# A change to a kernel

A Trainium2 kernel in Tile for eight cores. Each change is traced through the code before it is run; then its result is given, and at the end why.

## The inputs

From the reference program:

~~~python
D_MODEL = 1024
BATCH = 1
SEQ = 512
DEPTH = 2
N_META = 16
BLOCK_Q = 128
MIX_WIDTH = D_MODEL // 2
V_HEAD_DIM = 64
MLA_HEADS = MIX_WIDTH // V_HEAD_DIM
QK_NOPE_DIM = 64
QK_ROPE_DIM = 32
QK_HEAD_DIM = QK_NOPE_DIM + QK_ROPE_DIM
Q_LORA_RANK = 3 * D_MODEL // 8
KV_LORA_RANK = D_MODEL // 4
ROPE_BASE = 10000.0
CONV_WIDTH = MIX_WIDTH
CONV_K = 3
S5_WIDTH = MIX_WIDTH
S5_GROUP = 16
S5_GROUPS = S5_WIDTH // S5_GROUP
S5_STATE = 64
N_BRANCH = 3
D_FF = 128 * ((8 * D_MODEL // 3 + 127) // 128)
ALPHA = (2.0 * DEPTH) ** 0.25
BETA = (8.0 * DEPTH) ** -0.25
LN_EPS = 1e-5
RMS_EPS = 1e-6
IN_SPLITS = (Q_LORA_RANK, KV_LORA_RANK, QK_ROPE_DIM, CONV_WIDTH, CONV_WIDTH, CONV_WIDTH, S5_WIDTH, N_BRANCH * D_MODEL)
D_IN = sum(IN_SPLITS)
kernel_name = "hybrid_mla_shortconv_s5_deepnorm_macaron"
~~~

The reference program's inputs, by name, type and shape, before any split over the cores:

~~~text
x: bfloat16 [1, 512, 1024]
meta: bfloat16 [16, 1024]
ffn1_w_gate: bfloat16 [2, 1024, 2816]
ffn1_w_up: bfloat16 [2, 1024, 2816]
ffn1_w_down: bfloat16 [2, 2816, 1024]
ln1_g: bfloat16 [2, 1024]
ln1_b: bfloat16 [2, 1024]
w_in: bfloat16 [2, 1024, 5792]
mla_q_norm_g: bfloat16 [2, 384]
mla_w_uq: bfloat16 [2, 384, 768]
mla_kv_norm_g: bfloat16 [2, 256]
mla_w_ukv: bfloat16 [2, 256, 1024]
mla_w_o: bfloat16 [2, 512, 1024]
conv_w: bfloat16 [2, 3, 512]
conv_b: bfloat16 [2, 512]
conv_w_out: bfloat16 [2, 512, 1024]
s5_a_re: bfloat16 [2, 32, 64]
s5_a_im: bfloat16 [2, 32, 64]
s5_log_dt: bfloat16 [2, 32]
s5_b_re: bfloat16 [2, 32, 64, 16]
s5_b_im: bfloat16 [2, 32, 64, 16]
s5_c_re: bfloat16 [2, 32, 16, 64]
s5_c_im: bfloat16 [2, 32, 16, 64]
s5_d: bfloat16 [2, 32, 16]
s5_w_glu: bfloat16 [2, 512, 512]
s5_b_glu: bfloat16 [2, 512]
s5_w_out: bfloat16 [2, 512, 1024]
w_o: bfloat16 [2, 1024, 1024]
ln2_g: bfloat16 [2, 1024]
ln2_b: bfloat16 [2, 1024]
ffn2_w_gate: bfloat16 [2, 1024, 2816]
ffn2_w_up: bfloat16 [2, 1024, 2816]
ffn2_w_down: bfloat16 [2, 2816, 1024]
ln3_g: bfloat16 [2, 1024]
ln3_b: bfloat16 [2, 1024]
~~~

## The kernel

This version passes the check below. Parts that the changes do not touch are left out, as marked.

~~~python
import math
import numpy as np
import ml_dtypes
from concourse import mybir
import concourse.bass as bass
G = [list(range(8))]
ACT = mybir.ActivationFunctionType
OP = mybir.AluOpType
BF = mybir.dt.bfloat16
F32 = mybir.dt.float32
I32 = mybir.dt.int32
T, H, S, NT, F = 528, 264, 8, 33, 8
QB = 88
ALPHA = math.sqrt(2.0)
PI = math.pi
TURN = 6.283185
MAGIC = 1.5 * 2.0 ** 23
def input_shard_spec():
    a = ("core_a", "core_b", "hbm")
    col = (None, None, a)
    row = (None, a, None)
    return {
# ... lines 23 to 33 left out
    pos = np.arange(T, dtype=np.float32)
# ... lines 35 to 43 left out
    dup = np.zeros((128, 128), np.float32)
# ... lines 45 to 50 left out
    ident = np.eye(128, dtype=np.float32)
# ... lines 52 to 62 left out
    return ident.astype(b), cst.astype(b), np.concatenate([tq, dup, ident], axis=1), tk
def kernel(tc, ins, outs):
    nc = tc.nc
    V, A, P, PE, SP = nc.vector, nc.scalar, nc.gpsimd, nc.tensor, nc.sync
    from contextlib import ExitStack
    es = ExitStack()
    with es:
# ... lines 70 to 72 left out
        xp = es.enter_context(tc.sbuf_pool(name="xp", bufs=2))
        sp = es.enter_context(tc.sbuf_pool(name="sp", bufs=2))
        pp = es.enter_context(tc.psum_pool(name="pp", bufs=3))
        ps1 = es.enter_context(tc.psum_pool(name="ps1", bufs=2))
        def pair():
            return pp.tile([128, 2, 512], F32, name="pair", tag="pair")
        def single(shape=(128, 512), dt=F32):
            return ps1.tile(list(shape), dt, name="single", tag="single")
        k_id, k_cst, k_f32, k_tk = _consts()
        ident = cp.tile([128, 128], BF, name="ident")[:]
        SP.dma_start(out=ident, in_=nc.inline_tensor(k_id, name="kident")[:, :])
        cst = cp.tile([128, 128 + QB + 2], BF, name="cst")
        sel, mask, selr = cst[:, 0:128], cst[:, 128:128 + QB], cst[:, 128 + QB:130 + QB]
        tqd = cp.tile([128, T + 256], F32, name="tqd")
        tq, dup, identf = tqd[:, 0:T], tqd[:, T:T + 128], tqd[:, T + 128:T + 256]
        tkc = cp.tile([32, T], F32, name="tkc")
        m8 = [cp.tile([128, 8, H], BF, name="m8%d" % h) for h in range(2)]
        xg = [[cp.tile([128, 8, H], BF, name="xg%d%d" % (h, i)) for i in range(2)] for h in range(2)]
        rv = [cp.tile([128, 8, H], BF, name="rv%d" % h) for h in range(2)]
        cg = [cp.tile([128, 6, H], BF, name="cg%d" % h) for h in range(2)]
        eb = [cp.tile([128, 16, H], BF, name="eb%d" % h) for h in range(2)]
# ... lines 94 to 103 left out
        def nxt():
            nsem[0] += 1
            return cc.sems[nsem[0] - 1]
        def reduce_scatter(h, i):
            s = nxt()
            inc = cc.remote_dma_broadcast_einops(rv[h][:], m8[h][:], remote_sem=s,
                                                 rearrange="R p S f -> S p R f")
            cc.wait_inc(s, inc, acquire=[rv[h][:]])
        def gather(dst, src, pat, **sizes):
            s = nxt()
            inc = cc.remote_dma_broadcast_einops(dst, src, remote_sem=s, repeat=pat, sizes=sizes or None)
            cc.wait_inc(s, inc, acquire=[dst])
        def tmp2(tag):
            t = sp.tile([128, 2, 2, H], BF, name="t" + tag, tag=tag, bufs=1)
            return t[:].rearrange("p a b t -> p (a b t)")
        def tmp3(tag):
            t = sp.tile([128, 3, H], F32, name="t" + tag, tag=tag, bufs=1)
            return t[:].rearrange("p a t -> p (a t)").bitcast(BF)[:, 0:1024]
# ... lines 122 to 125 left out
        xr = [x05, mv[0][:, 0:1024],
              tmp3("gt1"), mv[1][:, 0:1024], mv[1][:, 1024:2048], x05[32:40]]
        def load_block(i):
            t0, n, r = blocks[i]
            src = ins["meta"][:, :] if r is None else ins["x"][0, r:r + n, :]
            SP.dma_start(out=xr[i][0:n, :], in_=src)
# ... lines 132 to 135 left out
        W = [dict(), dict()]
        gates = cp.tile([1, 64], BF, name="gates")
        hist = []
        def paced(out, in_):
            if len(hist) > 1:
                n = len(hist)
                SP.dma_start(out=gates[0:1, n % 64:n % 64 + 1], in_=hist[-2])
            SP.dma_start(out=out, in_=in_)
            v = out[0:1] if len(out.shape) == 2 else out[0:1, 0]
            hist.append(v[0:1, 0:1])
        def load_ffn_paced(l, nm):
            alloc_ffn(l, nm)
            wg, wu, wd = W[l][nm]
            for t, n in ((wg, "_w_gate"), (wu, "_w_up")):
                src = ins[nm + n][l].rearrange("(k p) c -> p k c", p=128)
                for k in range(0, 8, 4):
                    paced(t[:, k:k + 4], src[:, k:k + 4])
            d = ins[nm + "_w_down"][l]
            for k in range(2):
                paced(wd[:, k], d[128 * k:128 * k + 128])
            paced(wd[0:96, 2], d[256:352])
        def alloc_ffn(l, nm):
            wg = ffp.tile([128, 8, 352], BF, name="wg", tag="wg")
            wu = ffp.tile([128, 8, 352], BF, name="wu", tag="wu")
            wd = ffp.tile([128, 3, 1024], BF, name="wd", tag="wd")
            W[l][nm] = (wg, wu, wd)
        def load_gate(l, nm):
            alloc_ffn(l, nm)
            SP.dma_start(out=W[l][nm][0][:], in_=ins[nm + "_w_gate"][l].rearrange("(k p) c -> p k c", p=128))
        def load_up(l, nm):
            SP.dma_start(out=W[l][nm][1][:], in_=ins[nm + "_w_up"][l].rearrange("(k p) c -> p k c", p=128))
        def load_ffn(l, nm):
            load_gate(l, nm)
            load_up(l, nm)
        def load_down(l, nm):
            wd = W[l][nm][2]
            d = ins[nm + "_w_down"][l]
            SP.dma_start(out=wd[:, 0:2, :], in_=d[0:256].rearrange("(k p) c -> p k c", p=128))
            SP.dma_start(out=wd[0:96, 2, :], in_=d[256:352])
        def load_win(l):
            w = wp.tile([128, 8, 768], BF, name="win", tag="win")
            src = ins["w_in"][l].rearrange("(k p) c -> p k c", p=128)
            P.memset(w[:, :, 80:96], 0.0)
            SP.dma_start(out=w[:, :, 0:48], in_=src[:, :, bass.ds(pid * 48, 48)])
            SP.dma_start(out=w[:, :, 48:80], in_=src[:, :, bass.ds(pid * 32 + 384, 32)])
            SP.dma_start(out=w[:, :, 96:128], in_=src[:, :, 640:672])
            for j, off in enumerate((672 + 512, 672 + 1536, 672, 672 + 1024)):
                SP.dma_start(out=w[:, :, 128 + 64 * j:192 + 64 * j],
                             in_=src[:, :, bass.ds(pid * 64 + off, 64)])
            for i in range(3):
                SP.dma_start(out=w[:, :, 384 + 128 * i:512 + 128 * i],
                             in_=src[:, :, bass.ds(pid * 128 + 2720 + 1024 * i, 128)])
            W[l]["in"] = w
        def prep_mix(l):
            uq = W[l]["uq"]
            P.tensor_scalar(uq[:, :, 96:112], uq[:, :, 80:96], -1.0, 0.0, OP.mult, OP.add)
            P.tensor_copy(uq[:, :, 112:128], uq[:, :, 64:80])
        def load_mix(l):
            d = W[l]
            uq = wp.tile([128, 3, 128], BF, name="uq", tag="uq")
            wkv = wp.tile([128, 2, 128], BF, name="wkv", tag="wkv")
            wout = wp.tile([128, 3, 4, 128], BF, name="wout", tag="wout")
            glu = wp.tile([128, 4, 128], BF, name="glu", tag="glu")
            wo = wp.tile([128, 1024], BF, name="wo", tag="wo")
            def rows(dst, name, k):
                src = ins[name][l].rearrange("(r k j) c -> k r j c", r=8, k=k)
                for i in range(k):
                    SP.dma_start(out=dst[:, i], in_=src[i])
            rows(uq[:, :, 0:96], "mla_w_uq", 3)
            rows(wkv[:], "mla_w_ukv", 2)
            P.memset(glu[:, :, 0:64], 0.0)
            rows(glu[:, :, 64:128], "s5_w_glu", 4)
            for i, nm in enumerate(("mla_w_o", "conv_w_out", "s5_w_out")):
                rows(wout[:, i], nm, 4)
            SP.dma_start(out=wo[:], in_=ins["w_o"][l])
            d["uq"], d["wkv"] = uq, wkv
            d["out"], d["glu"], d["wo"] = wout, glu, wo
        lnraw = cp.tile([96, 128], BF, name="lnraw")
        prm = cp.tile([128, 3, 4], BF, name="prm")
        braw = cp.tile([128, 2, 4, 16], BF, name="braw")
        craw = cp.tile([128, 2, 2, 64], BF, name="craw")
        sm = cp.tile([128, 2, 8], BF, name="sm")
        P.memset(sm[:], 1.0)
        load_gate(0, "ffn1")
        SP.dma_start(out=prm[:, 0, :], in_=ins["s5_a_re"].rearrange("l (t g) n -> (g n) l t", g=2))
        SP.dma_start(out=prm[:, 1, :], in_=ins["s5_a_im"].rearrange("l (t g) n -> (g n) l t", g=2))
# ... lines 222 to 226 left out
        SP.dma_start(out=braw[:, 0], in_=ins["s5_b_re"].rearrange("l (t g) n h -> (g n) l t h", g=2))
        SP.dma_start(out=braw[:, 1], in_=ins["s5_b_im"].rearrange("l (t g) n h -> (g n) l t h", g=2))
# ... lines 229 to 234 left out
        cw = cp.tile([64, 6], BF, name="cw")
        SP.dma_start(out=cw[:], in_=ins["conv_w"].rearrange("l k c -> c (l k)"))
        SP.dma_start(out=sm[0:64, :, 3:4], in_=ins["conv_b"].rearrange("l c -> c l").unsqueeze(2))
        SP.dma_start(out=sm[64:128, :, 4:5], in_=ins["s5_b_glu"].rearrange("l c -> c l").unsqueeze(2))
        SP.dma_start(out=sm[64:128, :, 5:6], in_=ins["s5_d"].rearrange("l g h -> (g h) l").unsqueeze(2))
        SP.dma_start(out=sm[0:48, :, 6:7], in_=ins["mla_q_norm_g"].rearrange("l c -> c l").unsqueeze(2))
        SP.dma_start(out=sm[48:80, :, 6:7], in_=ins["mla_kv_norm_g"].rearrange("l c -> c l").unsqueeze(2))
        load_win(0)
        SP.dma_start(out=cst[:], in_=nc.inline_tensor(k_cst, name="kcst")[:, :])
        SP.dma_start(out=tkc[:], in_=nc.inline_tensor(k_tk, name="ktk")[:, :])
        SP.dma_start(out=tqd[:], in_=nc.inline_tensor(k_f32, name="kf32")[:, :])
# ... lines 246 to 248 left out
        def transpose_block(i):
            t0, n, r = blocks[i]
            h, t0 = divmod(t0, H)
            ps = single((128, 8, 128), BF)
            for f in range(8):
                PE.transpose(ps[:, f, 0:n], xr[i][0:n, f * 128:f * 128 + 128], idn[i])
            (V.tensor_copy if i % 2 else A.copy)(xg[h][1][:, :, t0:t0 + n], ps[:, :, 0:n])
        for i in (1, 0, 2):
            transpose_block(i)
        xown = [None, None]
        def own0(h):
            xo = xp.tile([128, 8, NT], F32, name="xr%d" % h, tag="xr%d" % h)
            V.tensor_copy(xo[:], xg[h][1][:, :, bass.ds(pidv * NT, NT)])
            xown[h] = xo
        ones = cp.tile([128, 128], BF, name="ones")
        P.memset(ones[:], 1.0 / 1024)
        lnp = cp.tile([128, 6, 2, 8], F32, name="lnp")
        def prep_ln():
            ps = single((128, 1024), BF)
            PE.transpose(ps[:, 0:96], lnraw[:, :], ident[0:96, 0:96])
            V.tensor_copy(lnp[:].rearrange("p a l f -> p (a l f)"), ps[:, 0:96])
        smf = cp.tile([128, 2, 8], F32, name="smf")
        tabC = cp.tile([128, 4, T], BF, name="tabC")
        tabS = cp.tile([128, 4, T], BF, name="tabS")
        mag = cp.tile([128, 4], F32, name="mag")
        BT = cp.tile([128, 8, 128], BF, name="BT")
        CT = cp.tile([128, 8, 128], BF, name="CT")
        CTn = cp.tile([128, 4, 128], BF, name="CTn")
        Dm = cp.tile([128, 2, 128], BF, name="Dm")
        bgl = cp.tile([128, 2], F32, name="bgl")
        th = cp.tile([128, 4], F32, name="th")
        def phases(l):
            posi = tmp2("z1").bitcast(I32)
            pos = tmp2("z0").bitcast(F32)
            P.iota(posi, pattern=[[1, T]], base=0, channel_multiplier=0)
            P.tensor_copy(pos, posi)
            ars = []
            for j, tag in enumerate(("pr", "qr", "bs", "z1")):
                i, ph = 2 * l + j // 2, (0.25, 0.0)[j % 2]
                ar = tmp2(tag).bitcast(F32)
                an = sp.tile([128, 3, H], F32, name="an", tag="gt1", bufs=1)[:].rearrange("p a t -> p (a t)")[:, 0:T]
                V.tensor_scalar(ar, pos, th[:, i:i + 1], ph, OP.mult, OP.add)
                V.tensor_scalar(an, ar, MAGIC, -MAGIC, OP.add, OP.add)
                V.tensor_sub(ar, ar, an)
                ars.append(ar)
            return ars
        def tables(l, ars):
            for j, ar in enumerate(ars):
                A.activation((tabC, tabS)[j % 2][:, 2 * l + j // 2, :], ar, ACT.Sin, scale=TURN)
        def transpose8(src, dst):
            ps = single((128, 8, 128), BF)
            sv = src.rearrange("p l t c x -> p (l t c) x")
            for i in range(8):
                PE.transpose(ps[:, i, :], sv[:, i, :], ident)
            V.tensor_copy(dst[:], ps[:])
        def prep_small():
            P.tensor_copy(smf[:], sm[:])
            P.tensor_copy(smf[0:64, :, 0:3], cw[:].rearrange("p (l k) -> p l k", l=2))
            P.tensor_scalar(bgl[:], smf[:, :, 4], 0.5, 0.0, OP.mult, OP.add)
            for l in range(2):
                P.tensor_scalar(Dm[:, l], ident, smf[:, l, 5:6], 0.0, OP.mult, OP.add)
        def prep_s5():
            pf = cp.tile([128, 3, 4], F32, name="pf")
            V.tensor_copy(pf[:], prm[:])
            are, aim = pf[:, 0, :], pf[:, 1, :]
            def t4(nm):
                return cp.tile([128, 4], F32, name=nm)
# ... lines 316 to 321 left out
            nn = cp.tile([128, 2, 4], F32, name="nn")
# ... lines 323 to 325 left out
            sc = cp.tile([128, 2, 4], F32, name="sc")
# ... lines 327 to 338 left out
            V.tensor_mul(nr[:], mag[:], sc[:, 0])
            V.tensor_scalar(nr[:], nr[:], -1.0, None, OP.add)
            V.tensor_mul(ni[:], mag[:], sc[:, 1])
            V.tensor_mul(den[:], are, are)
# ... lines 343 to 351 left out
            V.tensor_sub(t1[:], t1[:], t2[:])
            V.tensor_mul(ci[:], t1[:], den[:])
            yield
            X = tmp2("z1")[:, 0:1024].rearrange("p (l t c x) -> p l t c x", l=2, t=2, c=2)
            P.memset(X, 0.0)
            b1 = cp.tile([128, 4, 16], F32, name="b1")
            b2 = cp.tile([128, 4, 16], F32, name="b2")
            bb = cp.tile([128, 2, 2, 2, 16], F32, name="bb")
# ... lines 360 to 367 left out
            for c in range(2):
                for t in range(2):
                    for g in range(2):
                        o = 64 + (2 * t + g) * 16
                        P.tensor_copy(X[g * 64:g * 64 + 64, :, t, c, o:o + 16],
                                      bb[g * 64:g * 64 + 64, c, :, t, :])
            transpose8(X, BT)
            yield
            mk = cp.tile([128, 4], F32, name="mk")
            V.reduce_sum(mk[64:128, :], ident[64:128, 64:128].rearrange("p (a b) -> p a b", a=4),
                         axis=mybir.AxisListType.X)
            Y = tmp2("z1")[:, 0:1024].rearrange("p (l t c x) -> p l t c x", l=2, t=2, c=2)
            P.memset(Y, 0.0)
            for t in range(2):
                for g in range(2):
# ... lines 383 to 386 left out
            V.tensor_scalar(CTn[:], CT[:].rearrange("p (i c) x -> p i c x", c=2)[:, :, 0], -1.0, None, OP.mult)
        own0(0)
        prep_ln()
        class X0:
            def __init__(self, h):
                self.h = h
            def rhs(self, f):
                return xg[self.h][1][:, f]
            def out(self, ap):
                return ap
        class XG:
            def __init__(self, t):
                self.t = t
            def rhs(self, f):
                return self.t[:, :, f * NT:f * NT + NT]
            def out(self, ap):
                return ap.rearrange("p (s t) -> p s t", s=8)
        xcur = [X0(0), X0(1)]
        xlow = [None, None]
        def evac_rows(h, mm, scale, on_dve=False):
            for j in range(4):
                ps = pair()
# ... lines 409 to 412 left out
                if on_dve:
                    for i in range(2):
                        V.tensor_scalar(o[:, i], src[:, i], scale, None, OP.mult)
                else:
                    A.activation(o, src, ACT.Copy, scale=scale)
                yield
        def ffn(l, nm, h, ri, on_dve=False):
            wg, wu, wd = W[l][nm]
            x = xcur[h]
            hs = sp.tile([128, 3, H], BF, name="hs", tag="hs")
            for m in range(3):
                n = 128 if m < 2 else 96
                ps = pair()
                for i, w in enumerate((wg, wu)):
                    for f in range(8):
                        PE.matmul(x.out(ps[0:n, i, 0:H]), w[:, f, m * 128:m * 128 + n], x.rhs(f),
                                  start=f == 0, stop=f == 7)
                t = sp.tile([128, H], F32, name="ft", tag="ft")
                A.activation(t[0:n], ps[0:n, 0, 0:H], ACT.Tanh, scale=0.5)
                V.scalar_tensor_tensor(t[0:n], t[0:n], 1.0, ps[0:n, 0, 0:H], OP.add, OP.mult)
                V.tensor_mul(hs[0:n, m], t[0:n], ps[0:n, 1, 0:H])
                yield
            def mm(f, out):
                for k in range(3):
                    n = 128 if k < 2 else 96
                    PE.matmul(out, wd[0:n, k, f * 128:f * 128 + 128], hs[0:n, k],
                              start=k == 0, stop=k == 2)
            yield from evac_rows(h, mm, 0.25, on_dve)
            reduce_scatter(h, ri)
        def rsqrt(v, n, p, tag):
            yi = sp.tile([128, n], I32, name="rq" + tag, tag="rq" + tag)
            y = yi[0:p].bitcast(F32)
            V.tensor_scalar(yi[0:p], v.bitcast(I32), 1, None, OP.logical_shift_right)
            V.tensor_scalar(yi[0:p], yi[0:p], -1.0, 1597463007.0, OP.mult, OP.add)
            t = sp.tile([128, n], F32, name="rt" + tag, tag="rt" + tag)
            V.tensor_mul(t[0:p], y, v)
            V.tensor_mul(t[0:p], t[0:p], y)
            V.scalar_tensor_tensor(t[0:p], t[0:p], -10.0 / 3.0, t[0:p], OP.add, OP.mult)
            V.scalar_tensor_tensor(y, t[0:p], 5.0, y, OP.add, OP.mult)
            return y
        def layer_norm(l, i, h, last=False):
            pz = single()
            for r in range(8):
                PE.matmul(pz[:, 0:H], ident, rv[h][:, r], start=r == 0, stop=r == 7)
            z = sp.tile([128, 8, NT], F32, name="lnz", tag="lnz")
            V.scalar_tensor_tensor(z[:].rearrange("p f t -> p (f t)"), xown[h][:].rearrange("p f t -> p (f t)"),
                                   ALPHA, pz[:, 0:H], OP.mult, OP.add)
            zz = sp.tile([128, 8, 2, NT], BF, name="zz", tag="zz")
            A.activation(zz[:, :, 1], z[:], ACT.Square)
            V.tensor_copy(zz[:, :, 0], z[:])
            yield
            ps = single()
            for f in range(8):
                PE.matmul(ps[:, 0:2 * NT], ones[:], zz[:, f].rearrange("p a t -> p (a t)"), start=f == 0, stop=f == 7)
            ms = sp.tile([128, NT], F32, name="lnm", tag="lnm")
            A.activation(ms[:], ps[:, 0:NT], ACT.Square)
            mb = ps[:, 0:NT].unsqueeze(1).broadcast_to([128, 8, NT])
            V.tensor_sub(z[:], z[:], mb)
            vr = sp.tile([128, NT], F32, name="lnv", tag="lnv")
            V.scalar_tensor_tensor(vr[:], ps[:, NT:2 * NT], 1e-5, ms[:], OP.add, OP.subtract)
            vr = rsqrt(vr[:], NT, 128, "ln")
            V.scalar_tensor_tensor(z[:], z[:], 0.375, vr.unsqueeze(1).broadcast_to([128, 8, NT]), OP.mult, OP.mult)
            yield
            xo = sp.tile([128, 8, NT], BF, name="xo", tag="xo")
            gb = [(lnp[:, 2 * i, l, f:f + 1], lnp[:, 2 * i + 1, l, f:f + 1]) for f in range(8)]
            for f in range(8):
                V.tensor_scalar(xo[:, f], z[:, f], gb[f][0], gb[f][1], OP.mult, OP.add)
            if last:
                ps = single((128, 8, 128), BF)
                for f in range(8):
                    PE.transpose(ps[0:NT, f, :], xo[:, f, :], ident)
                xt = m8[h][0:NT].rearrange("p s f -> p (s f)")[:, 0:1024]
                V.tensor_copy(xt, ps[0:NT].rearrange("p f c -> p (f c)"))
                store(h, xt)
                return
            dst = xg[h][(l * 3 + i) % 2]
            gather(dst[:], xo[:].rearrange("p f t -> p (f t)"), "R p f -> S p R f")
            xcur[h] = XG(dst)
            xf = xp.tile([128, 8, NT], F32, name="xr%d" % h, tag="xr%d" % h)
            for f in range(8):
                P.tensor_scalar(xf[:, f], z[:, f], gb[f][0], gb[f][1], OP.mult, OP.add)
            xown[h] = xf
            if i == 0:
                xl = sp.tile([128, 8, NT], BF, name="xl", tag="xl", bufs=1)
                P.tensor_sub(xl[:], xf[:], xo[:])
                low = xg[h][(l * 3 + i + 1) % 2]
                gather(low[:], xl[:].rearrange("p f t -> p (f t)"), "R p f -> S p R f")
                xlow[h] = XG(low)
        L = [dict(), dict()]
        def proj_tile(l, h, c0, out, fine=False):
            xs = [xcur[h], xlow[h]] if fine else [xcur[h]]
            for i, x in enumerate(xs):
                for f in range(8):
                    PE.matmul(x.out(out), W[l]["in"][:, f, c0:c0 + 128], x.rhs(f),
                              start=i + f == 0, stop=i == len(xs) - 1 and f == 7)
        def proj_a(l, h):
            d = L[h]
            ps = single()
            proj_tile(l, h, 0, ps[:, 0:H], fine=True)
            kc = d["kc"] = kcs[h]
            hs = slice(H * h, H * h + H)
            V.tensor_mul(kc[0:32], ps[96:128, 0:H], tkc[:, hs])
            V.tensor_mul(kc[32:64], ps[96:128, 0:H], tqd[96:128, hs])
            sq = sp.tile([128, H], BF, name="csq", tag="csq")
            A.activation(sq[0:80], ps[0:80, 0:H], ACT.Square)
            yield
            PE.matmul(ps[:, 0:H], sel[0:80], sq[0:80], start=False, stop=True, skip_group_check=True)
            cs = sp.tile([128, H], BF, name="cs", tag="cs")
            A.activation(cs[0:96], ps[0:96, 0:H], ACT.Copy, scale=smf[0:96, l, 6:7])
            gather(cg[h][:], cs[0:96], "R (k j) t -> S (R j) k t", k=6, j=16)
        def proj_b(l, h):
            d = L[h]
            ps = pair()
            proj_tile(l, h, 128, ps[:, 0, 0:H], fine=True)
            bu = sp.tile([128, H], BF, name="bu%d" % h, tag="bu%d" % h, bufs=1)
            A.copy(bu[64:128], ps[64:128, 0, 0:H])
            b32 = sp.tile([64, H], F32, name="b32", tag="b32", bufs=1)
            A.copy(b32[:], ps[0:64, 0, 0:H])
            d["bu"] = bu
            yield
            proj_tile(l, h, 256, ps[:, 1, 0:H], fine=True)
            xb = sp.tile([128, H], F32, name="xb", tag="xb")
            A.copy(xb[64:128], ps[0:64, 1, 0:H])
            uc = ucs[l]
            if h == 0:
                P.memset(uc[:, 0:2], 0.0)
            V.tensor_mul(uc[:, 2 + H * h:2 + H * h + H], ps[64:128, 1, 0:H], xb[64:128])
            e2 = sp.tile([128, H], BF, name="e2", tag="e2")
            d["e2"] = e2
            y = sp.tile([64, H], F32, name="cy", tag="cy", bufs=1)
            y2 = sp.tile([64, H], F32, name="cy2", tag="cy2", bufs=1)
            o = H * h
            P.tensor_scalar(y[:], uc[:, o:o + H], smf[0:64, l, 0:1], smf[0:64, l, 3:4], OP.mult, OP.add)
            P.tensor_scalar(y2[:], uc[:, o + 1:o + 1 + H], smf[0:64, l, 1:2], 0.0, OP.mult, OP.add)
            P.tensor_add(y[:], y[:], y2[:])
            P.tensor_scalar(y2[:], uc[:, o + 2:o + 2 + H], smf[0:64, l, 2:3], 0.0, OP.mult, OP.add)
            P.tensor_add(y[:], y[:], y2[:])
            P.tensor_mul(e2[0:64], y[:], b32[:])
            yield
            bs = sp.tile([128, 2, 2, H], BF, name="bs", tag="bs", bufs=1)
            for t in range(2):
                ps = pair()
                for c in range(2):
                    PE.matmul(ps[:, c, 0:H], BT[64:128, (l * 2 + t) * 2 + c, :], bu[64:128], start=True, stop=True)
                A.copy(bs[:, t], ps[:, :, 0:H])
            hs = slice(H * h, H * h + H)
            cb = tabC[:, 2 * l:2 * l + 2, hs].unsqueeze(2).broadcast_to([128, 2, 2, H])
            sb_ = tabS[:, 2 * l:2 * l + 2, hs].unsqueeze(2).broadcast_to([128, 2, 2, H])
            d["cb"], d["sb"] = cb, sb_
            pr = sp.tile([128, 2, 2, H], BF, name="pr", tag="pr", bufs=1)
            qr = sp.tile([128, 2, 2, H], BF, name="qr", tag="qr", bufs=1)
            for t in range(2):
                V.tensor_mul(pr[:, t], bs[:, t], cb[:, t])
                V.tensor_mul(qr[:, t], bs[:, t], sb_[:, t])
            V.tensor_add(bs[:, :, 0], pr[:, :, 0], qr[:, :, 1])
            V.tensor_sub(bs[:, :, 1], pr[:, :, 1], qr[:, :, 0])
            z = sp.tile([128, 2, 2, H], BF, name="z%d" % h, tag="z%d" % h, bufs=1)
            zp = L[0].get("z") if h else None
            d["z"] = z
            yield
            for t in range(2):
                if t:
                    yield
                for c in range(2):
                    V.tensor_tensor_scan(z[:, t, c], mag[:, 2 * l + t:2 * l + t + 1].broadcast_to([128, H]),
                                         bs[:, t, c],
                                         zp[:, t, c, H - 1:H] if h else 0.0, OP.mult, OP.add)
        def proj_c(l, h):
            d = L[h]
            gt = sp.tile([128, 3, H], F32, name="gt%d" % h, tag="gt%d" % h, bufs=1)
            for i in range(3):
                ps = single()
                proj_tile(l, h, 384 + 128 * i, ps[:, 0:H])
                A.activation(gt[:, i], ps[:, 0:H], ACT.Tanh, scale=0.5)
                d["gt"] = gt
                yield
        def s5_y(l, h):
            d = L[h]
            z = d["z"]
            pr = sp.tile([128, 2, 2, H], BF, name="pr2", tag="pr", bufs=1)
            qr = sp.tile([128, 2, 2, H], BF, name="qr2", tag="qr", bufs=1)
            for t in range(2):
                V.tensor_mul(pr[:, t], z[:, t], d["cb"][:, t])
                V.tensor_mul(qr[:, t], z[:, t], d["sb"][:, t])
            ps = single()
            y = ps[:, 0:H]
            PE.matmul(y, Dm[64:128, l], d["bu"][64:128], start=True, stop=False)
            for t in range(2):
                i = (l * 2 + t) * 2
                PE.matmul(y, CT[:, i], pr[:, t, 0], start=False, stop=False)
                PE.matmul(y, CT[:, i + 1], pr[:, t, 1], start=False, stop=False)
                PE.matmul(y, CTn[:, i // 2], qr[:, t, 1], start=False, stop=False)
                PE.matmul(y, CT[:, i + 1], qr[:, t, 0], start=False, stop=t == 1)
            r = slice(64, 128)
            sq = sp.tile([128, H], F32, name="gsq", tag="gsq", bufs=1)
            A.activation(sq[r], ps[r, 0:H], ACT.Square)
            V.tensor_scalar(sq[r], sq[r], 0.044715, 1.0, OP.mult, OP.add)
            V.tensor_mul(sq[r], sq[r], ps[r, 0:H])
            th = sp.tile([128, H], BF, name="gth", tag="gth")
            A.activation(th[r], sq[r], ACT.Tanh, scale=math.sqrt(2 / PI))
            V.scalar_tensor_tensor(d["e2"][r], th[r], 1.0, ps[r, 0:H], OP.add, OP.mult)
            gather(e2g[h], d["e2"][:], "R (k j) t -> S (R j) k t", k=8, j=16)
        def glu(l, h):
            d = L[h]
            ps = single()
            for k in range(4):
                PE.matmul(ps[:, 0:H], W[l]["glu"][:, k], e2g[h][:, 4 + k], start=k == 0, stop=k == 3)
            r = slice(64, 128)
            th = sp.tile([128, H], BF, name="uth", tag="gth")
            A.activation(th[r], ps[r, 0:H], ACT.Tanh, scale=0.25, bias=bgl[r, l:l + 1])
            e3 = sp.tile([128, H], BF, name="e3", tag="e3")
            V.scalar_tensor_tensor(e3[r], th[r], 1.0, d["e2"][r], OP.add, OP.mult)
            gather(e3g[h], e3[r], "R (k j) t -> S (R j) k t", k=4, j=16)
        def attn(l, h):
# ... lines 627 to 633 left out
            v6 = sp.tile([128, 6], F32, name="v6", tag="v6")
            sv = st[0:QB, 0:6].rearrange("p (b a) -> p a b", a=2)
            V.tensor_scalar(v6[0:QB, 0:3], sv[:, 1], 1.0 / 256, 1e-6, OP.mult, OP.add)
            V.tensor_scalar(v6[0:QB, 3:6], sv[:, 0], 1.0 / 384, 1e-6, OP.mult, OP.add)
            rs = rsqrt(v6[0:QB], 6, QB, "at")
            V.tensor_scalar(rs[:, 0:3], rs[:, 0:3], 0.375, None, OP.mult)
            V.tensor_scalar(rs[:, 3:6], rs[:, 3:6], 0.375 * 96 ** -0.5, None, OP.mult)
            ps = single()
            for b in range(3):
                for k in range(2):
                    PE.matmul(ps[0:QB, b * 128:b * 128 + 128], c[:, 3 + k, b * QB:b * QB + QB], W[l]["wkv"][:, k],
                              start=k == 0, stop=k == 1)
            kt = kts[h]
            for b in range(3):
                V.tensor_scalar(kt[0:QB, b, 0:64], ps[0:QB, b * 128:b * 128 + 64], rs[:, b:b + 1], None, OP.mult)
                A.activation(vh[0:QB, 3 * h + b, 0:64], ps[0:QB, b * 128 + 64:b * 128 + 128], ACT.Copy, scale=rs[:, b:b + 1])
            yield
            ps = single()
            PE.matmul(ps[:, 0:H], dup, d["kc"][:], start=True, stop=False)
            for b in range(3):
                PE.matmul(ps[:, b * QB:b * QB + QB], kt[0:QB, b], identf[0:QB, 0:QB], start=False, stop=b == 2)
            kl = kls[l]
            A.copy(kh[:, hs], ps[:, 0:H])
            V.tensor_sub(kl[:, hs], ps[:, 0:H], kh[:, hs])
            ps = single()
            for k in range(3):
                PE.matmul(ps[:, 0:H], W[l]["uq"][:, k], c[:, k], start=k == 0, stop=k == 2)
            qf = sp.tile([128, H], F32, name="qf", tag="qf", bufs=1)
            V.tensor_mul(qf[:], ps[:, 0:H], tq[:, hs])
            qh = sp.tile([128, H], BF, name="qh", tag="qh")
            A.copy(qh[:], qf[:])
            ql = sp.tile([128, H], BF, name="ql", tag="ql")
            V.tensor_sub(ql[:], qf[:], qh[:])
            ot = sp.tile([64, H], BF, name="ot", tag="ot")
            yield
            pts = []
            for qb in range(3):
                gb = 3 * h + qb
                nk = (gb + 1) * QB
                s = pair()
                sf = s[:].rearrange("p a b -> p (a b)")
                qs = qh[:, qb * QB:qb * QB + QB]
                lo = min(nk - QB, 512)
                segs = [(0, nk - QB), (nk - QB, nk)]
                base = nk - QB
                doff = base if nk <= 512 else 512
                qsl = ql[:, qb * QB:qb * QB + QB]
                for a, b in ((qs, kh), (qs, kl), (qsl, kh)):
                    if base:
                        PE.matmul(sf[0:QB, 0:base], a, b[:, 0:base], start=a is qs and b is kh,
# ... lines 684 to 687 left out
                mx = sp.tile([128, 4], F32, name="mx", tag="mx")
                pt = sp.tile([128, 6 * QB], BF, name="pt", tag="pt", bufs=3)
# ... lines 690 to 709 left out
            for qb in range(3):
# ... lines 711 to 716 left out
                pT = sp.tile([128, 6 * QB], BF, name="pT", tag="pT")
# ... lines 718 to 725 left out
        def mix(l, h):
            d = L[h]
            wout = W[l]["out"]
            acc = []
            for i, src in ((1, e2g[h]), (0, e4g[h]), (2, e3g[h])):
                ps = single()
                for k in range(4):
                    PE.matmul(ps[:, 0:H], wout[:, i, k], src[:, k], start=k == 0, stop=k == 3)
                m = sp.tile([128, H], F32, name="mm", tag="mm", bufs=3)
                V.scalar_tensor_tensor(m[:], d["gt"][:, i], 1.0, ps[:, 0:H], OP.add, OP.mult)
                acc.append(m)
            V.tensor_add(acc[0][:], acc[0][:], acc[1][:])
            mx = sp.tile([128, H], BF, name="mx", tag="mixb")
            V.scalar_tensor_tensor(mx[:], acc[2][:], 0.25, acc[0][:], OP.mult, OP.add)
            yield
            def mm(f, out):
                PE.matmul(out, W[l]["wo"][:, f * 128:f * 128 + 128], mx[:], start=True, stop=True)
            yield from evac_rows(h, mm, 0.5)
            reduce_scatter(h, 1)
        ucs, khs, kls, vhs = [], [], [], []
        for l in range(2):
            ucs.append(cp.tile([64, T + 2], F32, name="uc%d" % l))
            khs.append(cp.tile([128, T], BF, name="kh%d" % l))
            kls.append(cp.tile([128, T], BF, name="kl%d" % l))
            v = cp.tile([128, 6, 128], BF, name="vh%d" % l)
# ... lines 751 to 753 left out
        for h in range(2):
            k = cp.tile([128, H], F32, name="kc%d" % h)
            P.memset(k[64:128], 0.0)
            kcs.append(k)
            k = cp.tile([128, 3, 128], F32, name="kt%d" % h)
            P.memset(k[:, :, 64:128], 0.0)
            kts.append(k)
        def store(h, xt):
            gather(fin[h], xt, "R t (a f) -> S (a t) R f", a=2)
            o = outs[0][0]
            for a in range(2):
                cs = slice(a * 512, a * 512 + 512)
                src = fin[h][a * NT:a * NT + NT]
                if h:
                    SP.dma_start(out=o[248:512, cs].rearrange("(r t) c -> t r c", r=8), in_=src)
                else:
                    SP.dma_start(out=o[0:17, cs], in_=src[16:NT, 0])
                    SP.dma_start(out=o[17:248, cs].rearrange("(r t) c -> t r c", r=7), in_=src[:, 1:8])
        def run(*gens):
            for g in gens:
                for _ in g or ():
                    pass
        def step(g, n=1):
            for _ in range(n):
                next(g, None)
        def weave(main, side, at):
            i = 0
            for _ in main:
                i += 1
                if i in at:
                    step(side)
            run(side)
        def once(f, *a):
            f(*a)
            return
            yield
        def _wr(n, f):
            def g(*a, **k):
                nm = '%s%s' % (n, str(a[:3]).replace(' ', ''))
                print('MARK B %s x %s' % (nm, nc.get_next_instruction_name()))
                r = f(*a, **k)
                print('MARK E %s x %s' % (nm, nc.get_next_instruction_name()))
                if hasattr(r, '__next__'):
                    def h():
                        i = 0
                        while True:
                            i += 1
                            print('MARK B %s.%d x %s' % (nm, i, nc.get_next_instruction_name()))
                            try:
                                next(r)
                            except StopIteration:
                                print('MARK E %s.%d x %s' % (nm, i, nc.get_next_instruction_name()))
                                return
                            print('MARK E %s.%d x %s' % (nm, i, nc.get_next_instruction_name()))
                            yield
                    return h()
                return r
            return g
        ffn = _wr('ffn', ffn)
        layer_norm = _wr('layer_norm', layer_norm)
        proj_a = _wr('proj_a', proj_a)
        proj_b = _wr('proj_b', proj_b)
        proj_c = _wr('proj_c', proj_c)
        s5_y = _wr('s5_y', s5_y)
        attn = _wr('attn', attn)
        glu = _wr('glu', glu)
        mix = _wr('mix', mix)
        es.enter_context(tc.manual_schedule())
        def ffn_ln(f, n):
            step(f)
            step(n)
            step(f)
            step(n)
            step(f)
            step(n)
            run(f, n)
        sp5 = prep_s5()
        a = ffn(0, "ffn1", 0, 0)
        step(a)
        step(sp5)
        step(a)
        step(sp5)
        step(a)
        for i in range(3, 6):
            transpose_block(i)
        own0(1)
        step(sp5)
        run(a)
        step(sp5)
        b = ffn(0, "ffn1", 1, 0)
        lnA = layer_norm(0, 0, 0)
        step(b, 2)
        step(lnA)
        step(b)
        step(lnA)
        step(b)
        run(lnA, b, sp5)
        prep_small()
        prep_mix(0)
        load_ffn_paced(1, "ffn1")
        for l in range(2):
            if l:
                ffn_ln(ffn(l, "ffn1", 0, 0), layer_norm(0, 2, 1))
                ffn_ln(ffn(l, "ffn1", 1, 0), layer_norm(l, 0, 0))
            cA, aA, bA, lnB = proj_c(l, 0), proj_a(l, 0), proj_b(l, 0), layer_norm(l, 0, 1)
            atA, atB = attn(l, 0), attn(l, 1)
            step(cA, 2)
            step(aA)
            step(lnB)
            step(bA)
            run(aA)
            step(lnB)
            step(bA)
            run(lnB)
            step(cA)
            step(atA)
            step(bA)
            step(atA)
            cB, aB, bB = proj_c(l, 1), proj_a(l, 1), proj_b(l, 1)
            step(atA)
            step(cB)
            step(atA)
            step(cB)
            step(bA)
            step(atA)
            step(aB)
            step(atA)
            run(aB)
            step(bB)
            step(bA)
            step(atA)
            step(bB)
            run(atA)
            s5_y(l, 0)
            step(cB)
            step(bB)
            step(atB, 2)
            glu(l, 0)
            if l == 0:
                load_win(1)
            step(atB)
            step(bB)
            step(atB)
            step(atB)
            mx = mix(l, 0)
            step(mx)
            step(bB)
            step(atB)
            step(atB)
            run(mx)
            run(atB)
            s5_y(l, 1)
            lnA, mx = layer_norm(l, 1, 0), mix(l, 1)
            step(lnA)
            glu(l, 1)
            run(lnA)
            run(mx)
            if l == 0:
                load_mix(1)
                ars = phases(1)
                tables(1, ars)
            ffn_ln(ffn(l, "ffn2", 0, 2), layer_norm(l, 1, 1))
            ffn_ln(ffn(l, "ffn2", 1, 2), layer_norm(l, 2, 0, last=l == 1))
            if l == 0:
                load_ffn_paced(1, "ffn2")
                prep_mix(1)
        run(layer_norm(1, 2, 1, last=True))
~~~

## The check

Each version is built for the chip and then run in the instruction-level simulator with its race detector on. The run must end, and the outputs must be finite and agree with the reference within bounds. A version can fail by a data race, a semaphore race, a deadlock, NaN or inf, wrong values, a read of memory that it has not written, or a refusal by the build. The simulator fills memory that was never written with NaN and refuses most reads of bytes that still belong to an earlier tile. Tile gives a tile its slot at its first write; tiles of one tag take their slots in the order in which the code first writes them, while other ready work may be reordered; a deadlock over slots is found when the kernel is built. The race detector takes semaphore waits and drains, with what follows from them, as order. Queue order serves between TensorE's matmuls and transposes, except in the row-tile case below; on another engine it does not order a compute instruction's write after an earlier compute instruction's read, whatever the distance. It also counts as data races, when nothing orders them, two engines on one PSUM bank and 32-partition quadrant, reads included; two matmuls from different row tiles of one tiling mode into one bank and quadrant; and two Pool instructions in which different Q7 cores both read or both write the same 16 partitions, the cores being counted from each operand's start partition. A wait on an engine's compute instruction covers its earlier compute instructions. Most reads of SBUF or PSUM bytes last written under another tensor's name are refused, padding included.

## Change 1, to the kernel above

~~~diff
--- before.py
+++ after.py
@@ -277,19 +277,23 @@
         Dm = cp.tile([128, 2, 128], BF, name="Dm")
         bgl = cp.tile([128, 2], F32, name="bgl")
         th = cp.tile([128, 4], F32, name="th")
+        posi, pos = tmp2("z1").bitcast(I32), tmp2("z0").bitcast(F32)
         def phases(l):
-            posi = tmp2("z1").bitcast(I32)
-            pos = tmp2("z0").bitcast(F32)
-            P.iota(posi, pattern=[[1, T]], base=0, channel_multiplier=0)
-            P.tensor_copy(pos, posi)
+            if l == 0:
+                P.iota(posi, pattern=[[1, T]], base=0, channel_multiplier=0)
+                P.tensor_copy(pos, posi)
+            E = P if l else V
             ars = []
             for j, tag in enumerate(("pr", "qr", "bs", "z1")):
                 i, ph = 2 * l + j // 2, (0.25, 0.0)[j % 2]
                 ar = tmp2(tag).bitcast(F32)
-                an = sp.tile([128, 3, H], F32, name="an", tag="gt1", bufs=1)[:].rearrange("p a t -> p (a t)")[:, 0:T]
-                V.tensor_scalar(ar, pos, th[:, i:i + 1], ph, OP.mult, OP.add)
-                V.tensor_scalar(an, ar, MAGIC, -MAGIC, OP.add, OP.add)
-                V.tensor_sub(ar, ar, an)
+                if l:
+                    an = tabS[:, 2:4].rearrange("p a t -> p (a t)").bitcast(F32)
+                else:
+                    an = sp.tile([128, 3, H], F32, name="an", tag="gt1", bufs=1)[:].rearrange("p a t -> p (a t)")[:, 0:T]
+                E.tensor_scalar(ar, pos, th[:, i:i + 1], ph, OP.mult, OP.add)
+                E.tensor_scalar(an, ar, MAGIC, -MAGIC, OP.add, OP.add)
+                E.tensor_sub(ar, ar, an)
                 ars.append(ar)
             return ars
         def tables(l, ars):
@@ -352,7 +356,7 @@
             V.tensor_sub(t1[:], t1[:], t2[:])
             V.tensor_mul(ci[:], t1[:], den[:])
             yield
-            X = tmp2("z1")[:, 0:1024].rearrange("p (l t c x) -> p l t c x", l=2, t=2, c=2)
+            X = tmp3("gt0").rearrange("p (l t c x) -> p l t c x", l=2, t=2, c=2)
             P.memset(X, 0.0)
             b1 = cp.tile([128, 4, 16], F32, name="b1")
             b2 = cp.tile([128, 4, 16], F32, name="b2")
@@ -369,14 +373,15 @@
                 for t in range(2):
                     for g in range(2):
                         o = 64 + (2 * t + g) * 16
-                        P.tensor_copy(X[g * 64:g * 64 + 64, :, t, c, o:o + 16],
+                        V.tensor_copy(X[g * 64:g * 64 + 64, :, t, c, o:o + 16],
                                       bb[g * 64:g * 64 + 64, c, :, t, :])
+            yield
             transpose8(X, BT)
             yield
             mk = cp.tile([128, 4], F32, name="mk")
             V.reduce_sum(mk[64:128, :], ident[64:128, 64:128].rearrange("p (a b) -> p a b", a=4),
                          axis=mybir.AxisListType.X)
-            Y = tmp2("z1")[:, 0:1024].rearrange("p (l t c x) -> p l t c x", l=2, t=2, c=2)
+            Y = tmp3("gt1").rearrange("p (l t c x) -> p l t c x", l=2, t=2, c=2)
             P.memset(Y, 0.0)
             for t in range(2):
                 for g in range(2):
@@ -423,12 +428,14 @@
             for m in range(3):
                 n = 128 if m < 2 else 96
                 ps = pair()
+                t = sp.tile([128, H], F32, name="ft", tag="ft")
                 for i, w in enumerate((wg, wu)):
                     for f in range(8):
                         PE.matmul(x.out(ps[0:n, i, 0:H]), w[:, f, m * 128:m * 128 + n], x.rhs(f),
                                   start=f == 0, stop=f == 7)
-                t = sp.tile([128, H], F32, name="ft", tag="ft")
-                A.activation(t[0:n], ps[0:n, 0, 0:H], ACT.Tanh, scale=0.5)
+                    if i == 0:
+                        A.activation(t[0:n], ps[0:n, 0, 0:H], ACT.Tanh, scale=0.5)
+                        yield
                 V.scalar_tensor_tensor(t[0:n], t[0:n], 1.0, ps[0:n, 0, 0:H], OP.add, OP.mult)
                 V.tensor_mul(hs[0:n, m], t[0:n], ps[0:n, 1, 0:H])
                 yield
@@ -474,9 +481,13 @@
             V.scalar_tensor_tensor(z[:], z[:], 0.375, vr.unsqueeze(1).broadcast_to([128, 8, NT]), OP.mult, OP.mult)
             yield
             xo = sp.tile([128, 8, NT], BF, name="xo", tag="xo")
+            xf = xp.tile([128, 8, NT], F32, name="xr%d" % h, tag="xr%d" % h)
             gb = [(lnp[:, 2 * i, l, f:f + 1], lnp[:, 2 * i + 1, l, f:f + 1]) for f in range(8)]
             for f in range(8):
-                V.tensor_scalar(xo[:, f], z[:, f], gb[f][0], gb[f][1], OP.mult, OP.add)
+                V.tensor_scalar((xo if i else xf)[:, f], z[:, f], gb[f][0], gb[f][1], OP.mult, OP.add)
+            if i == 0:
+                V.tensor_copy(xo[:], xf[:])
+            xown[h] = xf
             if last:
                 ps = single((128, 8, 128), BF)
                 for f in range(8):
@@ -488,13 +499,12 @@
             dst = xg[h][(l * 3 + i) % 2]
             gather(dst[:], xo[:].rearrange("p f t -> p (f t)"), "R p f -> S p R f")
             xcur[h] = XG(dst)
-            xf = xp.tile([128, 8, NT], F32, name="xr%d" % h, tag="xr%d" % h)
-            for f in range(8):
-                P.tensor_scalar(xf[:, f], z[:, f], gb[f][0], gb[f][1], OP.mult, OP.add)
-            xown[h] = xf
+            if i:
+                for f in range(8):
+                    P.tensor_scalar(xf[:, f], z[:, f], gb[f][0], gb[f][1], OP.mult, OP.add)
             if i == 0:
                 xl = sp.tile([128, 8, NT], BF, name="xl", tag="xl", bufs=1)
-                P.tensor_sub(xl[:], xf[:], xo[:])
+                V.tensor_sub(xl[:], xf[:], xo[:])
                 low = xg[h][(l * 3 + i + 1) % 2]
                 gather(low[:], xl[:].rearrange("p f t -> p (f t)"), "R p f -> S p R f")
                 xlow[h] = XG(low)
@@ -537,6 +547,7 @@
             if h == 0:
                 P.memset(uc[:, 0:2], 0.0)
             V.tensor_mul(uc[:, 2 + H * h:2 + H * h + H], ps[64:128, 1, 0:H], xb[64:128])
+            yield
             e2 = sp.tile([128, H], BF, name="e2", tag="e2")
             d["e2"] = e2
             y = sp.tile([64, H], F32, name="cy", tag="cy", bufs=1)
@@ -647,14 +658,6 @@
             for b in range(3):
                 V.tensor_scalar(kt[0:QB, b, 0:64], ps[0:QB, b * 128:b * 128 + 64], rs[:, b:b + 1], None, OP.mult)
                 A.activation(vh[0:QB, 3 * h + b, 0:64], ps[0:QB, b * 128 + 64:b * 128 + 128], ACT.Copy, scale=rs[:, b:b + 1])
-            yield
-            ps = single()
-            PE.matmul(ps[:, 0:H], dup, d["kc"][:], start=True, stop=False)
-            for b in range(3):
-                PE.matmul(ps[:, b * QB:b * QB + QB], kt[0:QB, b], identf[0:QB, 0:QB], start=False, stop=b == 2)
-            kl = kls[l]
-            A.copy(kh[:, hs], ps[:, 0:H])
-            V.tensor_sub(kl[:, hs], ps[:, 0:H], kh[:, hs])
             ps = single()
             for k in range(3):
                 PE.matmul(ps[:, 0:H], W[l]["uq"][:, k], c[:, k], start=k == 0, stop=k == 2)
@@ -664,6 +667,14 @@
             A.copy(qh[:], qf[:])
             ql = sp.tile([128, H], BF, name="ql", tag="ql")
             V.tensor_sub(ql[:], qf[:], qh[:])
+            yield
+            ps = single()
+            PE.matmul(ps[:, 0:H], dup, d["kc"][:], start=True, stop=False)
+            for b in range(3):
+                PE.matmul(ps[:, b * QB:b * QB + QB], kt[0:QB, b], identf[0:QB, 0:QB], start=False, stop=b == 2)
+            kl = kls[l]
+            A.copy(kh[:, hs], ps[:, 0:H])
+            V.tensor_sub(kl[:, hs], ps[:, 0:H], kh[:, hs])
             ot = sp.tile([64, H], BF, name="ot", tag="ot")
             yield
             pts = []
@@ -820,57 +831,61 @@
         mix = _wr('mix', mix)
         es.enter_context(tc.manual_schedule())
         def ffn_ln(f, n):
-            step(f)
+            step(f, 2)
             step(n)
             step(f)
             step(n)
             step(f)
             step(n)
-            run(f, n)
-        sp5 = prep_s5()
-        a = ffn(0, "ffn1", 0, 0)
-        step(a)
-        step(sp5)
-        step(a)
-        step(sp5)
-        step(a)
-        for i in range(3, 6):
-            transpose_block(i)
-        own0(1)
-        step(sp5)
-        run(a)
-        step(sp5)
-        b = ffn(0, "ffn1", 1, 0)
-        lnA = layer_norm(0, 0, 0)
-        step(b, 2)
-        step(lnA)
-        step(b)
-        step(lnA)
-        step(b)
-        run(lnA, b, sp5)
-        prep_small()
-        prep_mix(0)
-        load_ffn_paced(1, "ffn1")
+            run(n, f)
+        with tc.manual_schedule():
+            sp5 = prep_s5()
+            a = ffn(0, "ffn1", 0, 0)
+            step(a, 2)
+            step(sp5)
+            step(a, 2)
+            step(sp5)
+            step(a, 2)
+            for i in range(3, 6):
+                transpose_block(i)
+            own0(1)
+            step(sp5)
+            run(a)
+            step(sp5)
+            ars = phases(1)
+            step(sp5, 2)
+            b = ffn(0, "ffn1", 1, 0)
+            lnA = layer_norm(0, 0, 0)
+            step(b, 4)
+            step(lnA)
+            step(b)
+            step(lnA)
+            step(b)
+            run(lnA, b)
+            tables(1, ars)
+            run(sp5)
+            prep_small()
+            prep_mix(0)
+            load_ffn_paced(1, "ffn1")
+        es.enter_context(tc.manual_schedule(engines={mybir.EngineType.PE, mybir.EngineType.Pool, mybir.EngineType.SP}))
         for l in range(2):
             if l:
                 ffn_ln(ffn(l, "ffn1", 0, 0), layer_norm(0, 2, 1))
                 ffn_ln(ffn(l, "ffn1", 1, 0), layer_norm(l, 0, 0))
             cA, aA, bA, lnB = proj_c(l, 0), proj_a(l, 0), proj_b(l, 0), layer_norm(l, 0, 1)
+            cB, aB, bB = proj_c(l, 1), proj_a(l, 1), proj_b(l, 1)
             atA, atB = attn(l, 0), attn(l, 1)
             step(cA, 2)
             step(aA)
             step(lnB)
+            run(aA)
             step(bA)
-            run(aA)
             step(lnB)
             step(bA)
+            step(cA)
             run(lnB)
-            step(cA)
             step(atA)
-            step(bA)
-            step(atA)
-            cB, aB, bB = proj_c(l, 1), proj_a(l, 1), proj_b(l, 1)
-            step(atA)
+            step(bA, 2)
             step(cB)
             step(atA)
             step(cB)
@@ -878,40 +893,41 @@
             step(atA)
             step(aB)
             step(atA)
+            step(bA)
+            step(atA)
             run(aB)
             step(bB)
-            step(bA)
             step(atA)
             step(bB)
-            run(atA)
+            step(atA)
             s5_y(l, 0)
             step(cB)
-            step(bB)
-            step(atB, 2)
-            glu(l, 0)
+            run(atA)
             if l == 0:
                 load_win(1)
             step(atB)
+            step(bB, 2)
+            step(atB)
+            glu(l, 0)
             step(bB)
-            step(atB)
+            step(atB, 2)
+            step(bB)
             step(atB)
             mx = mix(l, 0)
             step(mx)
-            step(bB)
             step(atB)
+            s5_y(l, 1)
             step(atB)
             run(mx)
             run(atB)
-            s5_y(l, 1)
             lnA, mx = layer_norm(l, 1, 0), mix(l, 1)
-            step(lnA)
             glu(l, 1)
+            step(lnA, 2)
+            step(mx)
             run(lnA)
             run(mx)
             if l == 0:
                 load_mix(1)
-                ars = phases(1)
-                tables(1, ars)
             ffn_ln(ffn(l, "ffn2", 0, 2), layer_norm(l, 1, 1))
             ffn_ln(ffn(l, "ffn2", 1, 2), layer_norm(l, 2, 0, last=l == 1))
             if l == 0:
~~~

### Trace

1. Diff, hunk by hunk.
   - `phases`: `posi` and `pos` are created once (tags z1, z0). Iota and copy run only for l=0. For l=1 the arithmetic moves to Pool, and `an` becomes an fp32 view of `tabS[:, 2:4]`.
   - `prep_s5`: X moves from z1 to gt0 and Y from z1 to gt1. X copies go from Pool to Vector. One yield is added.
   - `ffn`: `ft` is named earlier, Tanh sits between the gate and up matmuls, and each m gets one more yield.
   - `layer_norm`: `xf` is created earlier. For i=0 Vector writes `xf`, then copies it to `xo`, and `xl` moves to Vector.
   - `proj_b`: one yield after the `uc` write.
   - `attn`: the query block moves ahead of the key block, with one yield between.
   - Driver: new step order, `phases(1)` and `tables(1, ars)` pulled into the prologue, and a schedule restricted to PE, Pool and SP for the layer loop.

2. Is `pos` still valid in `phases(1)`? It is written by `P.tensor_copy(pos, posi)` when l is 0. The printed z0 users are `tmp2("z0")` and `proj_b`'s `z%d`, and the latter is first written in the layer loop, after the prologue. The call to `phases(0)` is in lines left out, as is the code that fills `th`. `posi` is needed only until the copy, so the j=3 `ar` taking z1 next is sound.

3. Does the scratch view fit? `tabS[:, 2:4]` is 2 x 528 bf16 = 2112 bytes, or 528 fp32, equal to T. Its offset is 2112 bytes, a multiple of 4. `tmp2` gives 4 x 264 x 2 = 2112 bytes, also 528 fp32.
   The view keeps the name `tabS`, so no other tensor's bytes are read. `tables(1)` later writes `tabS` rows 2 and 3 as bf16 in full, before `proj_b(1, h)` reads them. `tables(0)` touches only rows 0 and 1.

4. Does Pool reuse of `an` race? Trip j=0 writes `an`, and `P.tensor_sub(ar, ar, an)` reads it. Trip j=1 overwrites it. Both are accesses to one tile with overlapping bytes, and the tile's access history turns that into a wait. `y2` in `proj_b` has the same Pool write-read-write shape. All operands start at partition 0, so core k handles its own 16 partitions throughout. Operands are in SBUF, and the pointer scalar plus immediate is the form `P.tensor_scalar` already uses with `smf`.

5. Can the four `ar` tiles of l=1 be lost before `tables(1, ars)`? Between them run two `sp5` steps, ffn on half 1 and `layer_norm(0,0,0)`. Their visible tags are gt0, hs, ft and the ln names. X and Y left z1, so nothing printed takes pr, qr, bs or z1. `proj_b` takes those after `tables(1)`.

6. X and Y in gt0/gt1: 3 x 264 x 4 = 3168 bytes, of which 1024 bf16 = 2048 are used. The visible gt1 chain is x block 2, `an` of l=0, Y, then `proj_c`'s gt1. Block 2 is transposed before `prep_s5` starts. `P.memset(X, 0.0)` precedes the Vector copies into X, and `transpose8(X, BT)` follows; these are tracked accesses. The home of `x05` is left out.

7. `ffn`: `pair` is [128, 2, 512] fp32, so index 0 and index 1 are separate 2 KiB banks. Tanh reads bank 0 while PE fills bank 1. The Trainium skill's PSUM page makes only the same bank and quadrant collide, so these are clear of each other. `first_mm` on bank 1 clears no bits of bank 0. The segments per ffn are 6, then the evacuation. `step(a, 2)` three times gives 6, and `step(b, 4)` plus two steps gives 6, so `run` performs the evacuation.

8. `layer_norm`: is `xown[h] = xf` set too early? `z` was formed from the old `xown[h]` in the first segment, and the store to `xown` is in the third. For i=0, `xf` has all eight columns written, `xo` is copied from it, and `xl` is their difference. For i=1, or i=2 not last, Pool writes `xf` from the unchanged `z`. In the last call `xf` is never written, and no later line reads `xown`. With `bufs=2` the old and new tiles coexist.

9. `proj_b` step count: segments are projection 1, projection 2, conv, rotation, scan t=0, scan t=1, six in all. `bA` receives 1, 1, 2, the unchanged `step(bA)` between the hunks, and 1: six before `s5_y(l, 0)`. `bB` receives 1, 1, 2, 1, 1: six before `s5_y(l, 1)`. Segment 4 of `bB` reads `L[0]["z"]`, set in segment 4 of `bA`, and the scans of `bA` are already issued. `s5_y` therefore reads a complete z in both halves.

10. Single-buffered tags: `b32` is written in segment 1 and read in 3. `bA` reaches 3 before `bB` starts. `bs`, `pr`, `qr` of `bB` begin at its fourth step, after `s5_y(l, 0)` has taken and used pr and qr. `uc`: half 0's conv reads columns 0 to 265, and half 1 writes from 266.

11. Slots of `single` (2): `proj_a` holds one across its yield. For aA, `lnB`'s first segment takes and frees the other, then `run(aA)` ends it. For aB, two `atA` steps fall between; their score loop visibly uses `pair`, though its tail is left out. `attn`'s new first segment has the key-value and query tiles in turn, each freed by V or A reads that need no later PE work.

12. `attn` move: `qf` needs `c`, `W[l]["uq"]`, `tq` and `hs`, none produced by the key block. `kt` and `d["kc"]` are written before the new yield. `kh` and `kl` are written before the scores read them.

13. Creating `cB, aB, bB` before `lnB` ends: they are generators whose bodies run on the first step, so `xcur[1]` is read after `run(lnB)`. `load_win(1)` comes after `bB`'s second segment and `cB`'s third, the last readers of `W[0]["in"]`.

14. `mix(l, 1)` first step: `e2g`, `e3g`, `e4g` of half 1 come from `s5_y`, `glu` and the finished `atB`, all earlier. `lnA` needs `rv[0]`, received by `run(mx)` before.

15. Schedules: a second and a third `tc.manual_schedule` are entered while the first is open. The Trainium skill does not say how these nest. Leaving V and A free would not remove tracked dependencies.

16. Weighed: no printed line shows a fault. The riskiest new access is the fp32 scratch in `tabS`, closed by `tables(1, ars)` rewriting rows 2 and 3 before `proj_b(1, h)`. Left over are the nested schedules and slot order inside unseen lines. The forecast is a pass.

Verdict before the run: it passes the check (chance of passing: 70 in 100).

### Result

The version passed the check.

## Why change 1 passed

A near version failed with a data race:

~~~text
concourse.bass_interp.WorkerRaceCondition: Worker process crashed during simulation: 1 (exit code 1), 2 (exit code 1), 3 (exit code 1), 4 (exit code 1), 5 (exit code 1), 6 (exit code 1), 7 (exit code 1), 8 (exit code 1)
Worker 1 raised bass_rust.RaceCondition: Multi-core race on cg0_128: prior op issued by core 0, current op issued by core 2 (detected on core 0)
WRITE(cg0_128) without proper synchronization with prior op READ(cg0_128) which is core 0 PE instruction #419, but this WRITE is only synchronized with core 0 PE instructions through #418.
[cut]
~~~

From that version to this one:

~~~diff
--- before.py
+++ after.py
@@ -285,11 +285,10 @@
             E = P if l else V
             ars = []
-            ebv = [e[:].rearrange("p s t -> p (s t)").bitcast(F32) for e in eb]
             for j, tag in enumerate(("pr", "qr", "bs", "z1")):
                 i, ph = 2 * l + j // 2, (0.25, 0.0)[j % 2]
+                ar = tmp2(tag).bitcast(F32)
                 if l:
-                    ar, an = ebv[1][:, j * T:j * T + T], ebv[0][:, j * T:j * T + T]
+                    an = tabS[:, 2:4].rearrange("p a t -> p (a t)").bitcast(F32)
                 else:
-                    ar = tmp2(tag).bitcast(F32)
                     an = sp.tile([128, 3, H], F32, name="an", tag="gt1", bufs=1)[:].rearrange("p a t -> p (a t)")[:, 0:T]
                 E.tensor_scalar(ar, pos, th[:, i:i + 1], ph, OP.mult, OP.add)
@@ -358,5 +357,5 @@
             V.tensor_mul(ci[:], t1[:], den[:])
             yield
-            X = cg[0][:].rearrange("p k t -> p (k t)")[:, 0:1024].rearrange("p (l t c x) -> p l t c x", l=2, t=2, c=2)
+            X = tmp3("gt0").rearrange("p (l t c x) -> p l t c x", l=2, t=2, c=2)
             P.memset(X, 0.0)
             b1 = cp.tile([128, 4, 16], F32, name="b1")
@@ -383,5 +382,5 @@
             V.reduce_sum(mk[64:128, :], ident[64:128, 64:128].rearrange("p (a b) -> p a b", a=4),
                          axis=mybir.AxisListType.X)
-            Y = cg[1][:].rearrange("p k t -> p (k t)")[:, 0:1024].rearrange("p (l t c x) -> p l t c x", l=2, t=2, c=2)
+            Y = tmp3("gt1").rearrange("p (l t c x) -> p l t c x", l=2, t=2, c=2)
             P.memset(Y, 0.0)
             for t in range(2):
~~~

The risk lies in where the prologue's scratch lives. `cg` is the destination of a push: `gather(cg[h][:], cs[0:96], ...)` has every core write into the others' `cg[h]`. Peers' writes are remote, and `cc.wait_inc(s, inc, acquire=[dst])` holds this core's later accesses of `cg`. It does not make a peer wait for this core's earlier reads.

The near version put X in `cg[0]`, and `transpose8(X, BT)` reads X on PE. The message names just that: a write to `cg0_128` issued by core 2 against core 0's PE read #419, ordered only through #418. #419 is then one of the transposes of X, since the lines that differ take away no other PE read of `cg[0]`; which of the eight, the message does not say.

In the passing version `X = tmp3("gt0")` and `Y = tmp3("gt1")` are local `sp` tiles that no printed gather targets, so Tile's own tracking of local accesses covers every printed reader and writer. The near version's `ebv` views lay in `eb`; whether `eb` also receives remote writes depends on left-out lines, and that race is not run. `ar` now sits in `tmp2(tag)` and `an` in `tabS`, both local; `tables(1, ars)` rewrites rows 2 and 3 of `tabS` before `proj_b` reads them.

The deciding rule comes from the tools' source and the message: an acquire orders this core's later accesses, not a peer's push.

On a chip. No chip run of this version is shown, and a pass in the simulator leaves that open.

The trace in hindsight. Steps 3 to 6 decided it: the scratch is in local tiles whose accesses Tile tracks. The trace never asked which buffers peers write, so the danger of `cg`, the reason gt0 and gt1 are safe, went unnamed; its riskiest access, `tabS`, is only part of it.

Step 14 is loosely worded, but its conclusion holds: "`lnA` needs `rv[0]`, received by `run(mx)` before". `run(mx)` issues the collective and, through `cc.wait_inc(s, inc, acquire=[rv[h][:]])`, announces its count; it is `lnA`'s later read of `rv[0]` that waits for that count.

Recounted: 2112 bytes, 528 fp32, six segments each for ffn and `proj_b` hold.

Steps 2, 6 and 11 leaned partly on left-out lines. The pass settles, for the simulator, the nested schedules of step 15 and the slot order.

To carry over. When scratch is moved into or out of a buffer that peers push into by a collective, check what orders each peer's write after this core's last read of the scratch; an acquire on the receive orders this core's later accesses, not a peer's push.
